# FFN up-projection: a second Strassen-Winograd level for product 2 over pairs of blocks, with its own PSUM banks, sequence and operands

A Trainium2 kernel in Tile, reviewed for correctness before it was run.

## The reference

~~~python
import jax, jax.numpy as jnp
from jax import lax
import numpy as np
D_MODEL = 1024
BATCH = 1
SEQ = 1024
DEPTH = 2
CHUNK = 64
N_META = 16
EPS = 1e-6
GLA_HEADS = 4
GLA_DV = D_MODEL // 2 // GLA_HEADS
GLA_DK = GLA_DV // 2
GLA_LOWRANK = 16
GLA_TAU = 16.0
FOX_DH = 64
FOX_HEADS = D_MODEL // 2 // FOX_DH
Q_BLOCK = 128
FORGET_BIAS_INIT = 4.0
D_FF = 128 * (-(-8 * D_MODEL // (3 * 128)))
CONV_W = 3
GLA_WIDTH = GLA_HEADS * GLA_DV
FOX_WIDTH = FOX_HEADS * FOX_DH
MIX_WIDTH = GLA_WIDTH + FOX_WIDTH
IN_SIZES = (GLA_HEADS * GLA_DK, GLA_HEADS * GLA_DK, GLA_WIDTH, GLA_WIDTH, GLA_LOWRANK,
            FOX_WIDTH, FOX_WIDTH, FOX_WIDTH, FOX_HEADS)
N_IN = sum(IN_SIZES)
kernel_name = "hymba_style_gla_fox_convffn_streaming"
def rms_norm(x, g):
    xf = x.astype(jnp.float32)
    y = xf * lax.rsqrt(jnp.mean(xf * xf, axis=-1, keepdims=True) + EPS)
    return (y * g.astype(jnp.float32)).astype(x.dtype)
def chunk_kv_summary(k, v, log_a):
    log_b = jnp.cumsum(log_a, axis=3)
    log_end = log_b[:, :, :, -1:, :]
    u = jnp.einsum('bhntk,bhntv->bhnkv', k * jnp.exp(log_end - log_b), v)
    return u, jnp.exp(log_end[:, :, :, 0, :])
def gla_chunk_causal(q, k, v, log_a):
    B, L, H, _ = q.shape
    dv = v.shape[-1]
    n_chunks = (L - N_META) // CHUNK
    def split(t):
        t = jnp.transpose(t.astype(jnp.float32), (0, 2, 1, 3))
        d = t.shape[-1]
        return (t[:, :, :N_META].reshape(B, H, 1, N_META, d),
                t[:, :, N_META:].reshape(B, H, n_chunks, CHUNK, d))
    q_m, q_r = split(q)
    k_m, k_r = split(k)
    v_m, v_r = split(v)
    a_m, a_r = split(log_a)
    u_m, _ = chunk_kv_summary(k_m, v_m, a_m)
    s_meta = u_m[:, :, 0]
    u_r, decay_r = chunk_kv_summary(k_r, v_r, a_r)
    def step(s, inp):
        u_c, d_c = inp
        s = d_c[..., None] * s + u_c
        return s, s
    _, states = lax.scan(step, s_meta, (jnp.moveaxis(u_r, 2, 0), jnp.moveaxis(decay_r, 2, 0)))
    states = jnp.moveaxis(states, 0, 2)
    o_m = jnp.einsum('bhtk,bhkv->bhtv', q_m[:, :, 0], s_meta)
    o_r = jnp.einsum('bhntk,bhnkv->bhntv', q_r, states).reshape(B, H, n_chunks * CHUNK, dv)
    o = jnp.concatenate([o_m, o_r], axis=2)
    return jnp.transpose(o, (0, 2, 1, 3))
def forgetting_attention(q, k, v, log_f):
    B, L, H, dh = q.shape
    n_blk = -(-L // Q_BLOCK)
    pad = n_blk * Q_BLOCK - L
    c = jnp.cumsum(log_f.astype(jnp.float32), axis=1)
    c_k = jnp.transpose(c, (0, 2, 1))
    c_q = jnp.pad(c, ((0, 0), (0, pad), (0, 0)), mode='edge')
    q_pad = jnp.pad(q.astype(jnp.float32) * dh ** -0.5, ((0, 0), (0, pad), (0, 0), (0, 0)))
    q_blocks = jnp.moveaxis(q_pad.reshape(B, n_blk, Q_BLOCK, H, dh), 1, 0)
    c_blocks = jnp.moveaxis(jnp.transpose(c_q.reshape(B, n_blk, Q_BLOCK, H), (0, 1, 3, 2)), 1, 0)
    kf = k.astype(jnp.float32)
    vf = v.astype(jnp.float32)
    key_pos = jnp.arange(L)
    def block(inp):
        q_b, c_b, start = inp
        logits = (jnp.einsum('bqhd,bkhd->bhqk', q_b, kf)
                  + c_b[..., None] - c_k[:, :, None, :])
        q_pos = start + jnp.arange(Q_BLOCK)
        logits = jnp.where(key_pos[None, :] <= q_pos[:, None], logits, -jnp.inf)
        return jnp.einsum('bhqk,bkhd->bqhd', jax.nn.softmax(logits, axis=-1), vf)
    out = lax.map(block, (q_blocks, c_blocks, jnp.arange(n_blk) * Q_BLOCK))
    out = jnp.moveaxis(out, 0, 1).reshape(B, n_blk * Q_BLOCK, H, dh)
    return out[:, :L]
def conv_ffn(x, w_up, conv_w, conv_b, w_down):
    h = x @ w_up
    L = h.shape[1]
    hp = jnp.pad(h, ((0, 0), (CONV_W - 1, 0), (0, 0)))
    hc = conv_b
    for j in range(CONV_W):
        hc = hc + hp[:, j:j + L] * conv_w[j]
    u, g = jnp.split(hc, 2, axis=-1)
    return (jax.nn.silu(g) * u) @ w_down
def setup_inputs(seed: int = 0) -> dict:
    key = jax.random.key(seed)
    ks = jax.random.split(key, 16)
    def nrm(k, shape, scale):
        return jax.random.normal(k, shape, jnp.float32) * scale
    return {
        'x': nrm(ks[0], (BATCH, SEQ, D_MODEL), 1.0),
        'meta_tokens': nrm(ks[1], (N_META, D_MODEL), 1.0),
        'attn_norm': 1.0 + nrm(ks[2], (DEPTH, D_MODEL), 0.02),
        'w_in': nrm(ks[3], (DEPTH, D_MODEL, N_IN), D_MODEL ** -0.5),
        'w_alpha_up': nrm(ks[4], (DEPTH, GLA_LOWRANK, GLA_HEADS * GLA_DK), GLA_LOWRANK ** -0.5),
        'b_alpha': nrm(ks[5], (DEPTH, GLA_HEADS * GLA_DK), 0.1),
        'b_forget': FORGET_BIAS_INIT + nrm(ks[6], (DEPTH, FOX_HEADS), 0.5),
        'gla_norm': 1.0 + nrm(ks[7], (DEPTH, GLA_WIDTH), 0.02),
        'fox_norm': 1.0 + nrm(ks[8], (DEPTH, FOX_WIDTH), 0.02),
        'w_out': nrm(ks[9], (DEPTH, MIX_WIDTH, D_MODEL), MIX_WIDTH ** -0.5),
        'ffn_norm': 1.0 + nrm(ks[10], (DEPTH, D_MODEL), 0.02),
        'w_up': nrm(ks[11], (DEPTH, D_MODEL, 2 * D_FF), D_MODEL ** -0.5),
        'conv_w': nrm(ks[12], (DEPTH, CONV_W, 2 * D_FF), CONV_W ** -0.5),
        'conv_b': nrm(ks[13], (DEPTH, 2 * D_FF), 0.02),
        'w_down': nrm(ks[14], (DEPTH, D_FF, D_MODEL), D_FF ** -0.5),
        'final_norm': 1.0 + nrm(ks[15], (D_MODEL,), 0.02),
    }
def reference(x, meta_tokens, attn_norm, w_in, w_alpha_up, b_alpha, b_forget, gla_norm,
              fox_norm, w_out, ffn_norm, w_up, conv_w, conv_b, w_down, final_norm):
    B = x.shape[0]
    meta = jnp.broadcast_to(meta_tokens[None].astype(x.dtype), (B, N_META, D_MODEL))
    h = jnp.concatenate([meta, x], axis=1)
    L = h.shape[1]
    cuts = np.cumsum(IN_SIZES)[:-1].tolist()
    for i in range(DEPTH):
        xn = rms_norm(h, attn_norm[i])
        gq, gk, gv, gr, glr, fq, fk, fv, ff = jnp.split(xn @ w_in[i], cuts, axis=-1)
        log_a = jax.nn.log_sigmoid((glr @ w_alpha_up[i] + b_alpha[i]).astype(jnp.float32)) / GLA_TAU
        o_gla = gla_chunk_causal(gq.reshape(B, L, GLA_HEADS, GLA_DK) * GLA_DK ** -0.5,
                                 gk.reshape(B, L, GLA_HEADS, GLA_DK),
                                 gv.reshape(B, L, GLA_HEADS, GLA_DV),
                                 log_a.reshape(B, L, GLA_HEADS, GLA_DK)).astype(h.dtype)
        o_gla = rms_norm(o_gla, gla_norm[i].reshape(GLA_HEADS, GLA_DV)).reshape(B, L, GLA_WIDTH)
        o_gla = o_gla * jax.nn.silu(gr)
        log_f = jax.nn.log_sigmoid((ff + b_forget[i]).astype(jnp.float32))
        o_fox = forgetting_attention(fq.reshape(B, L, FOX_HEADS, FOX_DH),
                                     fk.reshape(B, L, FOX_HEADS, FOX_DH),
                                     fv.reshape(B, L, FOX_HEADS, FOX_DH), log_f).astype(h.dtype)
        o_fox = rms_norm(o_fox, fox_norm[i].reshape(FOX_HEADS, FOX_DH)).reshape(B, L, FOX_WIDTH)
        h = h + jnp.concatenate([o_gla, o_fox], axis=-1) @ w_out[i]
        h = h + conv_ffn(rms_norm(h, ffn_norm[i]), w_up[i], conv_w[i], conv_b[i], w_down[i])
    return rms_norm(h, final_norm)[:, N_META:]
_drawn_inputs = setup_inputs
def setup_inputs(seed=0):
    import zlib
    import numpy as np
    out = dict(_drawn_inputs(seed))
    spreads = {}
    factors = {'gla_norm': 5.837,
     'fox_norm': 3.224,
     'ffn_norm': 3.241,
     'conv_b': 3.03,
     'final_norm': 2.872}
    for name, (base, spread) in spreads.items():
        noise = np.random.default_rng([zlib.crc32(name.encode()), seed]).standard_normal(out[name].shape)
        drawn = base * np.exp(spread * noise) if base else spread * noise
        out[name] = __import__('jax').numpy.asarray(drawn.astype(out[name].dtype))
    for name, factor in factors.items():
        out[name] = (out[name] * factor).astype(out[name].dtype)
    return out
~~~

## The kernel before

This version passed the check below.

Parts that the change does not touch are left out, as marked.

~~~python
from contextlib import ExitStack
import numpy as np
import concourse.bass as bass
import concourse.tile as tile
from concourse import mybir
from concourse._compat import with_exitstack
from concourse.masks import make_identity
F32 = mybir.dt.float32
F32R = mybir.dt.float32r
BF16 = mybir.dt.bfloat16
AF = mybir.ActivationFunctionType
ALU = mybir.AluOpType
AX = mybir.AxisListType
PSUM = bass.MemoryType.PSUM
DRAM = bass.MemoryType.DRAM
D = 1024
SEQ = 1024
DEPTH = 2
META = 16
T = META + SEQ
KD = D // 128
NFF = 22
EPS = 1e-6
BIG = 3.0e38
CH = [(0, 400), (400, 384), (784, 256)]
CH_LAST = [(8, 392), (400, 384), (784, 256)]
CH_OUT = [(16, 512), (528, 256), (784, 256)]
CTILES = [(0, 4), (4, 7), (7, 9)]
FT, NT, FIRST = 116, 9, 112
CH_FOX = [(0, 344), (344, 348), (692, 348)]
SCORES = [(0, 460), (460, 464), (924, 116)]
P_BUFS = 5
NSLOT = 33
M_GK, M_GQ, M_GV, M_GR, M_REM, M_FQ, M_FK, M_FV, M_WO, M_UP = 0, 2, 4, 8, 12, 13, 17, 21, 25, 33
N_M = M_UP + 2 * NFF
V_AN, V_FN, V_BA, V_CW, V_CB, V_GN, V_XN, V_BF = 0, 8, 16, 18, 150, 194, 198, 202
NV = 203
V_FIN = DEPTH * NV
GROUPS, LAST = (("n", 0, 3), ("s", 3, 8), ("r", 11, 4), ("r", 15, 4)), (19, 3)
HALVES, HALVES_LAST, HALVES_OUT = (0, 520, 520), (8, 524, 516), (16, 528, 512)
AHEAD = 4
NSPLIT = 4
N_DMA_SUM = 5
WARM = 12
class Slots:
    def __init__(self):
        self.free = []
        self.lent = []
    def add(self, pool, n, prefix):
        ids = [(pool, f"{prefix}{i}") for i in range(n)]
        self.free += ids
        return ids
# ... lines 53 to 55 left out
    def get(self, dtype, name, shape=(128, T), first=()):
        id = next((i for i in self.free if i in first), None) or next(i for i in self.free if i not in self.lent)
        self.free.remove(id)
        pool, tag = id
        t = pool.tile(list(shape), dtype, tag=tag, name=name)
        return Slot(t, id)
    def put(self, *slots):
        for s in slots:
            self.free.append(s.id)
class Slot:
    def __init__(self, t, id):
        self.t, self.id = t, id
    def __getitem__(self, i):
        return self.t[i]
class PsumTags:
    def __init__(self, tags):
        self.tags = tags
    def tile(self, shape, dtype, tag, name):
        pool, bufs = self.tags[tag]
        return pool.tile(shape, dtype, tag=tag, name=name, bufs=bufs)
class Work:
    def __init__(self):
        self.q, self.left, self.boxes, self.debt = [], 0.0, [], 0.0
    def after(self, box):
# ... lines 80 to 84 left out
    def run(self, us):
        us += self.debt
        while us > 0 and self.q:
            try:
                c = next(self.q[0])
                us -= c
                self.left -= c
            except StopIteration:
                self.q.pop(0)
        self.debt = us if self.q else 0.0
    def drain(self):
# ... lines 96 to 99 left out
class Kern:
    def __init__(self, ctx, tc, hT0, wm, wd, vec, wau, out):
        self.tc, self.nc, self.ctx = tc, tc.nc, ctx
        self.hT0, self.wm, self.wd, self.wau_d, self.out = hT0, wm, wd, wau, out
        nc = self.nc
        nc.scalar.preload_act_table_set("natural_log_exp_and_others")
        c = ctx.enter_context(tc.tile_pool(name="consts", bufs=1))
        self.vec = c.tile([128, V_FIN + 8], F32, name="vec")
        nc.scalar.dma_start(self.vec[:], vec)
        self.ident = c.tile([128, 128], F32, name="ident")
        make_identity(nc, self.ident[:])
        self.mask = c.tile([128, 128], F32, name="mask")
# ... lines 112 to 114 left out
        self.ones = c.tile([128, 128], F32, name="ones")
        nc.vector.memset(self.ones[:], 1.0)
        self.wp = ctx.enter_context(tc.tile_pool(name="w", bufs=3))
        self.slots = Slots()
        self.slots.add(ctx.enter_context(tc.tile_pool(name="slots", bufs=1)), NSLOT, "s")
        dp = ctx.enter_context(tc.tile_pool(name="dr", bufs=1, space=DRAM))
        self.hd = [dp.tile([128, T], F32, name=f"hd{k}") for k in range(KD)]
        self.mixd = [dp.tile([128, T], F32, name=f"mixd{k}") for k in range(KD)]
        self.ogd = [dp.tile([128, T], F32, name=f"ogd{k}") for k in range(4)]
        self.hm = [dp.tile([128, T], F32, name=f"hm{k}") for k in range(KD)]
        self.actd = [dp.tile([128, T], F32, name=f"actd{j}") for j in range(NFF)]
        self.cd = dp.tile([8, T], F32, name="cd")
        self.later = []
        self.att = self.mixing = False
    def v(self, lyr, off, i=0, rows=slice(None)):
        o = lyr * NV + off + i
        return self.vec[rows, o:o + 1]
    def weights(self, src, slots=None, keep=None):
# ... lines 133 to 135 left out
        if slots:
            HI, LO = slots
        for k0 in range(0, nk, 4):
            n = min(4, nk - k0)
            raw = self.wp.tile([128, 4, 128], F32, tag="raw", name="raw", bufs=4)
# ... lines 141 to 143 left out
            elif keep:
                hi, lo = (keep[0].tile([128, 4, 128], F32R, tag=t, name="keep", bufs=b) for t, b in keep[1][k0 // 4])
            else:
                hi = self.wp.tile([128, 4, 128], F32R, tag="hi", name="hi")
                lo = self.wp.tile([128, 4, 128], F32R, tag="lo", name="lo")
# ... lines 149 to 154 left out
    def narrow_weights(self, src):
        nc = self.nc
        parts = []
        for k0 in range(0, src.shape[1], 4):
            raw = self.wp.tile([128, 4, 128], F32, tag="raw", name="raw", bufs=4)
            nc.sync.dma_start(raw[:], src[:, k0:k0 + 4, :])
            both = self.wp.tile([128, 4, 128], F32R, tag="hi", name="both")
# ... lines 162 to 166 left out
    def stream(self, tiles):
        ahead = None
        for i, (src, f) in enumerate(tiles):
            w = ahead if ahead is not None else self.weights(src)
            ahead = self.weights(tiles[i + 1][0]) if i + 1 < len(tiles) else None
            f(w)
    def mm3(self, ps, w, x, c0, n, first, last, more=False):
        nc = self.nc
        (wh, wl), (xh, xl) = w, x
# ... lines 176 to 182 left out
    def unit(self, pp, box, src, ks, xs, c0, n, evac, before=None):
# ... lines 184 to 193 left out
        ps = pp.tile([128, 512], F32, tag="mm", name="mm")
# ... lines 195 to 200 left out
        yield 3 * mm_us(n)
    def add_tile(self, work, pp, src, xs, chunks, evac, ks=range(KD), w=None, before=None, slots=None):
        box = {"src": src, "work": work, "slots": slots}
        if w is not None:
# ... lines 205 to 208 left out
    def dense3(self, pp, w, xs, chunks, evac):
        pss = [pp.tile([128, 512], F32, tag="mm", name="mm") for _ in chunks]
        K = len(w)
# ... lines 212 to 215 left out
        for (c0, n), ps in zip(chunks, pss):
            evac(ps[:, :n], c0, n)
    def rsqrt(self, out, v, y0, a, pin=False, scale=1.0):
        nc = self.nc
        if pin:
# ... lines 221 to 242 left out
    def norm_square(self, nm, h, c0, n, add=None):
# ... lines 244 to 249 left out
        else:
            sq = nm["tp"].tile([128, nm.get("width", 400)], F32, tag="sq", name="sq", bufs=2)
            nc.scalar.activation(sq[:, :n], h, AF.Square)
            (add or nc.gpsimd).tensor_tensor(out=acc, in0=acc, in1=sq[:, :n], op=ALU.add)
    def norm_scale(self, nm, pp, c0, n, tag="mm"):
        nc = self.nc
        r = nm["r"][:, c0:c0 + n]
        if c0 not in nm["done"]:
            nm["done"].add(c0)
            ps = pp.tile([128, 512], F32, tag=tag, name="ssq")
# ... lines 260 to 264 left out
            vv = tp.tile([128, w], F32, tag="vv", name="vv", bufs=1)
            y0 = tp.tile([128, w], F32, tag="y0", name="y0", bufs=1)
            a = tp.tile([128, w], F32, tag="ra", name="ra", bufs=1)
# ... lines 268 to 270 left out
        return r
    def split(self, hi, lo, src, scale=None):
        nc = self.nc
        if scale is None:
# ... lines 275 to 287 left out
    def head(self, tiles, pp, nm, feed):
# ... lines 289 to 295 left out
        for j, (c0, n) in enumerate(CH):
            for t, (src, evac) in enumerate(tiles):
# ... lines 298 to 311 left out
                ps = pp.tile([128, 512], F32, tag=tags[i % 5], name="mm")
# ... lines 313 to 335 left out
    def gla_products(self, lyr, p, gp, pp, nm, g):
# ... lines 337 to 342 left out
        g["gvm"] = gvm = gp.tile([META, 2, 128], F32, tag="gvm", name="gvm", bufs=2)
# ... lines 344 to 350 left out
        def ev_v(hh):
            def ev(ps, c0, n):
                vt = gp.tile([128, 400], F32, tag="vt", name="vt", bufs=3)
# ... lines 354 to 356 left out
        W = lambda m: self.wm[lyr, m]
        return [(W(M_GK + p), ev_k), (W(M_GV + 2 * p), ev_v(0)), (W(M_GV + 2 * p + 1), ev_v(1)), (W(M_GQ + p), ev_q)]
    def gv_store(self, gv, gvm, hh):
        nc = self.nc
        def st(t0, nt, src, meta):
            if meta:
                nc.vector.tensor_copy(gvm[:, hh, :], src)
# ... lines 364 to 366 left out
    def to_natural(self, pp, src, c0, n, store):
        nc = self.nc
        t0, t1 = CTILES[[c for c, _ in CH].index(c0)]
        tr = pp.tile([128, 4, 128], F32, tag="tr", name="tr")
# ... lines 371 to 379 left out
    def gla_decay(self, lyr, p, gp, pp, g):
        nc = self.nc
        rem, gk = g["rem"], g["gk"]
        A = gp.tile([128, T], F32, tag="A", name="A")
        B = gp.tile([128, T], F32, tag="B", name="B")
        for c0, n in CH:
            z = pp.tile([128, 512], F32, tag="S", name="z")
# ... lines 387 to 397 left out
        g["dec"] = dec = gp.tile([128, 16], F32, tag="dec", name="dec", bufs=2)
# ... lines 399 to 401 left out
    def gla_steps(self, lyr, p, gp, pp, g, fill):
        nc = self.nc
        gk, gq, gv, gvm, dec = g["gk"], g["gq"], g["gv"], g["gvm"], g["dec"]
        S = None
        tail = []
        for (c0, n), (t0, t1) in zip([(0, META), (META, 384)] + CH[1:], [(0, 1), (1, 4)] + CTILES[1:]):
            nt = t1 - t0
            rows = META if t0 == 0 else 128
            kd = gp.tile([128, 3, 128], F32, tag="kd", name="kd", bufs=2)
            tr = pp.tile([128, 4, 128], F32, tag="tr", name="tr")
# ... lines 412 to 417 left out
            o = [pp.tile([128, 4, 128], F32, tag=("av", "tr")[hh], name="o") for hh in range(2)]
            us = []
            ub = {}
            for j, r0, r1, c in chunks:
                if r0 not in ub:
                    ub[r0] = pp.tile([128, 4, 128], F32, tag="S", name="u")
# ... lines 424 to 431 left out
            for u, (j, r0, r1, c) in zip(us, chunks):
                Sn = gp.tile([128, 128], F32, tag="St", name="St", bufs=8)
# ... lines 434 to 438 left out
                S = Sn
# ... lines 440 to 447 left out
            for hh in range(2):
                ps = o[hh][:rows, :nt, :]
                sq = gp.tile([128, 3, 128], F32, tag="osq", name="osq")
                nc.scalar.activation(sq[:rows, :nt, :], ps, AF.Square)
                vv = gp.tile([128, 3], F32, tag="ovv", name="ovv", bufs=2)
# ... lines 453 to 455 left out
                y0 = gp.tile([128, 3], F32, tag="oy", name="oy", bufs=2)[:rows, :nt]
                a = gp.tile([128, 3], F32, tag="oa", name="oa", bufs=2)[:rows, :nt]
                self.rsqrt(y0, vv[:rows, :nt], y0, a)
                on = gp.tile([128, 3, 128], F32, tag="on", name="on", bufs=2)
# ... lines 460 to 463 left out
            for hh in range(2):
                tr = pp.tile([128, 4, 128], F32, tag="tr", name="tr")
                for j in range(nt):
                    nc.tensor.transpose(tr[:, j, :rows], ons[hh][:rows, j, :], self.ident[:rows, :rows])
                og = gp.tile([128, 384], F32, tag="og", name="og", bufs=2)
# ... lines 469 to 473 left out
    def fox_products(self, lyr, p, work, sp, pp, nm, q, w=None):
# ... lines 475 to 482 left out
        q["Vm"] = Vm = self.vmp.tile([FT, 2, 2, 64], F32R, tag="Vm", name="Vm", bufs=2)
        lo, hi = slice(0, 64), slice(64, 128)
        def ev_q(ps, c0, n):
            cs = slice(c0, c0 + n)
            t = sp.tile([128, 400 if self.vt_bufs == 3 else 348], F32, tag="vt", name="qt", bufs=self.vt_bufs)[:, :n]
# ... lines 488 to 493 left out
        def ev_k(ps, c0, n):
            cs = slice(c0, c0 + n)
            t = sp.tile([128, 400 if self.vt_bufs == 3 else 348], F32, tag="vt", name="kt", bufs=self.vt_bufs)[:, :n]
# ... lines 497 to 503 left out
        def natural(vt, c0, n):
            t0 = 3 * [c for c, _ in CH_FOX].index(c0)
            tr = pp.tile([128, 4, 128], F32, tag="tr", name="tr")
# ... lines 507 to 515 left out
        def ev_v(ps, c0, n):
            vt = sp.tile([128, 400 if self.vt_bufs == 3 else 348], F32, tag="vt", name="vt", bufs=self.vt_bufs)
# ... lines 518 to 524 left out
    def gr_products(self, lyr, h, work, ap, pp, nm, dst=None):
        nc = self.nc
        def ev(ps, c0, n):
            og = ap.tile([128, 348], F32, tag="gog", name="gog", bufs=2)
            nc.sync.dma_start(og[:, :n], self.ogd[h][:, c0:c0 + n])
            e = ap.tile([128, 348], F32, tag="ge", name="ge", bufs=1)
            x = ap.tile([128, 348], F32, tag="vt", name="gx", bufs=self.vt_bufs)[:, :n]
            nc.vector.tensor_tensor(out=x, in0=ps, in1=nm["r"][:, c0:c0 + n], op=ALU.mult)
            e, og = e[:, :n], og[:, :n]
            y = ap.tile([128, 348], F32, tag="gy", name="gy", bufs=1)[:, :n]
# ... lines 535 to 552 left out
    def fox_scores(self, e, i, q, cb, den, ap, pp):
# ... lines 554 to 557 left out
        m = ap.tile([128, 3], F32, tag="m", name="m", bufs=4)
        Ss = []
        for c0, n in SCORES:
# ... lines 561 to 564 left out
            S = pp.tile([128, 512], F32, tag="S", name="S")
# ... lines 566 to 574 left out
        d3 = den if nch == 1 else ap.tile([128, 3], F32, tag="d3", name="d3", bufs=4)
        for ci, (S, n) in enumerate(Ss):
            if ci < 2:
                P = ap.tile([128, 4 * FT], F32, tag="P", name="P", bufs=P_BUFS)
            else:
                P = ap.tile([FT, FT], F32, tag="Ps", name="Ps", bufs=2)
# ... lines 581 to 586 left out
    def fox_transposes(self, i, ci, P, PT, qoff, pp):
# ... lines 588 to 590 left out
        tr = pp.tile([128, 4, 128], F32, tag="S" if ci == 2 else "tr", name="tr")
# ... lines 592 to 603 left out
    def fox_av(self, e, tiles, q, PT, avs, pp, part):
        nc = self.nc
        if part == 0:
            PT["av"] = pp.tile([128, 256], F32, tag="av", name="av")
# ... lines 608 to 628 left out
    def fox_fold(self, tiles, avs, den, ap, pp):
# ... lines 630 to 632 left out
        fo = pp.tile([128, 2, 2, 2, 64], F32, tag="S", name="fo")
# ... lines 634 to 638 left out
        f = ap.tile([128, 2, 2, 64], F32, tag="ff", name="ff", bufs=1)
        nc.scalar.copy(f[:rows, :nt], fo[:rows, :nt, :, 0])
        nc.vector.tensor_tensor(out=f[:rows, :nt], in0=fo[:rows, :nt, :, 1], in1=f[:rows, :nt], op=ALU.add)
        on = sq = ap.tile([128, 2, 2, 64], F32, tag="fon", name="fon", bufs=1)
        nc.scalar.activation(sq[:rows, :nt], f[:rows, :nt], AF.Square)
        vv, d2, y0, a = (ap.tile([128, 2, 2], F32, tag=f"f{x}", name=f"f{x}", bufs=2)[:rows, :nt] for x in "vdya")
# ... lines 645 to 654 left out
    def fox_store(self, lyr, p, tiles, on, ap, pp, mix):
        nc = self.nc
        n = FT * (len(tiles) - 1) + self.rows_of(tiles[-1])
        tr = pp.tile([128, 4, 128], F32, tag="S", name="tr")
# ... lines 659 to 667 left out
        st = ap.tile([128, 2 * FT], F32, tag="fst", name="fst", bufs=1)
        nc.scalar.mul(st[:, :n], trf[:, :n], self.v(lyr, V_XN, p))
        nc.gpsimd.dma_start(self.mixd[4 + p][:, c0:c0 + n], st[:, :n])
    def fox(self, lyr, ap, pp, qs, plan, mix3):
# ... lines 672 to 678 left out
        work, p_next = plan(-1), 0
        def at(slot, kind, f):
            due.setdefault((slot, kind), []).append(f)
        def run(slot, kind):
            for f in due.pop((slot, kind), ()):
                f()
        for n in range(len(steps) + 8):
# ... lines 686 to 694 left out
            if n < len(steps):
# ... lines 696 to 707 left out
                if e == 0 and ti == len(tiles) - 1:
                    state[p, g] = {"den": ap.tile([128, 2, 2], F32, tag="den", name="den", bufs=3)}
# ... lines 710 to 732 left out
    def fox_schedule(self, lyr, at, n, p, e, ti, i, tiles, Ps, st, q, ap, pp, mix3):
        PT = st[e]
        def T_(ci, P):
            def f():
                if ti == len(tiles) - 1 and ci == 0:
                    for key in range(2):
                        PT[key] = ap.tile([FT, 2, 4, 2 * FT], F32R, tag=f"PT{key}", name=f"PT{key}", bufs=1)
                    if i == NT - 1:
                        PT[2] = ap.tile([FT, 2, FT], F32R, tag="PT2", name="PT2", bufs=1)
# ... lines 742 to 749 left out
        def av(ci):
            def f():
                if e == 0 and ci == 0:
                    one = len(tiles) == 1
                    st["avs"] = ap.tile([128, 2, FT if one else 2 * FT], F32, tag="av1" if one else "avs",
# ... lines 755 to 766 left out
    def warm(self, pp):
        for i in range(WARM):
            ps = pp.tile([128, 512], F32, tag="S", name="warm")
            self.nc.tensor.matmul(ps[:, :128], self.ones[:], self.ones[:], start=True, stop=True)
    def attention(self, lyr, nm, hsrc, chunks, feed):
        tc, nc, s = self.tc, self.nc, self.slots
        with tc.tile_pool(name=f"aps{lyr}", bufs=2, space=PSUM, reuse_waits="tile") as pp2, \
                tc.tile_pool(name=f"aps1{lyr}", bufs=1, space=PSUM, reuse_waits="tile") as pp1, \
                tc.tile_pool(name=f"vm{lyr}", bufs=2, reuse_waits="tile") as self.vmp:
# ... lines 776 to 780 left out
            with tc.tile_pool(name=f"gla{lyr}", bufs=1, reuse_waits="tile") as gp:
                nm["tp"] = gp
                fd = feed(self.wm[lyr, M_REM])
                self.reset = gp.tile([128, T], BF16, name="reset")
# ... lines 785 to 787 left out
                wau = gp.tile([96, 256], F32, name="wau")
                nc.gpsimd.dma_start(wau[:], self.wau_d[:, lyr, :])
                self.wz = wz = gp.tile([96, 256], F32R, name="wz")
                rz = gp.tile([96, T], F32R, tag="rem", name="rz")
                rem = gp.tile([128, T], F32, tag="B", name="rem")
                lc = gp.tile([128, T], F32, tag="A", name="lc")
                lr = slice(32, 40)
                def ev_rem(ps, c0, n):
                    r = self.norm_scale(nm, pp, c0, n)
                    t = gp.tile([40, 400], F32, tag="rt", name="rt", bufs=2)[:, :n]
# ... lines 798 to 834 left out
            with tc.tile_pool(name=f"att{lyr}", bufs=2, reuse_waits="tile") as ap, \
                    tc.tile_pool(name=f"lent{lyr}", bufs=1, reuse_waits="tile") as lp:
                s.lent = s.add(lp, 2, f"a{lyr}_")
                box = {}
                KORD = (4, 5, 0, 1, 2, 3, 6)
                def plan(p):
# ... lines 841 to 854 left out
                    elif p == 4:
# ... lines 856 to 863 left out
                        own = box["own"] = [s.get(F32R, "wl", (128, KD, 128)) for _ in range(2)]
                        boxes = [{"src": self.wm[lyr, M_WO + m], "work": w, "slots": own if m % 2 else None}
                                 for m in range(NSPLIT)]
                        boxes[0]["w"] = box["wo"]["w"]
                        w.boxes += boxes
                        def split(j):
                            c0, n = CH[j]
                            for k in KORD:
                                self.split(mix[k][0][:, c0:c0 + n], mix[k][1][:, c0:c0 + n], land[k][:, c0:c0 + n])
                            for m in range(NSPLIT):
                                nc.gpsimd.dma_start(hT[m][:, c0:c0 + n], hsrc[m][:, c0:c0 + n])
                        split(2)
                        boxes[1]["w"] = self.weights(boxes[1]["src"], own)
                        def ev(m):
                            def f(ps, c0, n):
                                h = hT[m][:, c0:c0 + n]
                                nc.vector.tensor_tensor(out=h, in0=ps, in1=h, op=ALU.add)
                            return f
                        before = {(1, 2): lambda: split(1), (1, 1): lambda: split(0)}
                        for m, j in [(m, j) for j in (2, 1, 0) for m in (0, 1)] + [(m, j) for m in (2, 3) for j in (2, 1, 0)]:
                            c0, n = chunks[j]
# ... lines 885 to 887 left out
                self.fox(lyr, ap, pp, qs, plan, lambda: box["mix"][KD - 1])
                s.put(*box["own"])
                box["hT"].append(s.get(F32, "h7"))
            for m in range(NSPLIT, KD):
                nc.sync.dma_start(box["hT"][m][:, chunks[0][0]:T], hsrc[m][:, chunks[0][0]:T])
                s.drop(s.lent)
                s.lent = []
        self.att = self.mixing = False
        return box["mix"], box["hT"]
    def up_operand(self, lyr, j, p, fw, raws, odd):
        if (j, p) in ((2, 1), (2, 2), (3, 2), (4, 2)):
            src = fw.tile([128, 4, 128], F32, tag="raw2", name="raw2")
            self.nc.sync.dma_start(src[:], self.wm[lyr, M_UP + 2 * j][:, 4 * p - 4:4 * p, :])
            return self.up_split(src, fw, odd)
        return self.block_operand(self.wm[lyr, M_UP + 2 * j], self.wm[lyr, M_UP + 2 * j + 1], 4, j, p, fw, raws, odd, j < N_DMA_SUM)
    def block_operand(self, u, g, nk, j, p, fw, raws, odd, by_dma=False):
        nc = self.nc
        if j not in raws:
            q = raws[j] = {}
            for name, src, k0, own in (("A11", u, 0, True), ("A21", g, 0, False), ("A22", g, nk, False), ("A12", u, nk, True)):
                q[name] = self.wp.tile([128, 4, 128], F32, tag="raw", name="raw", bufs=4) if own else \
                    fw.tile([128, 4, 128], F32, tag="raw2", name="raw2")
                nc.sync.dma_start(q[name][:, :nk, :], src[:, k0:k0 + nk, :])
            if by_dma:
                q["S1"] = fw.tile([128, 4, 128], F32, tag="raw2", name="raw2")
                nc.sync.dma_start(q["S1"][:], g[:, 0:4, :])
                nc.gpsimd.dma_start(q["S1"][:], g[:, 4:8, :], accum_op=ALU.add)
        q = raws[j]
        def combine(out, a, b, op):
            if out not in q:
                q[out] = fw.tile([128, 4, 128], F32, tag="raw2", name="raw2")
            nc.vector.tensor_tensor(out=q[out][:, :nk, :], in0=q[a][:, :nk, :], in1=q[b][:, :nk, :], op=op)
        if p == 6:
            if "S1" not in q:
                combine("S1", "A21", "A22", ALU.add)
            combine("S2", "S1", "A11", ALU.subtract)
        elif p == 7:
            combine("A21", "A11", "A21", ALU.subtract)
        elif p == 3:
            combine("A12", "A12", "S2", ALU.subtract)
        src = q[{1: "A11", 2: "A12", 3: "A12", 4: "A22", 5: "S1", 6: "S2", 7: "A21"}[p]]
        return self.up_split(src, fw, odd, nk)
    def up_split(self, src, fw, odd, nk=4):
        nc = self.nc
        pool, x = (fw, "2") if odd else (self.wp, "")
        hi = pool.tile([128, 4, 128], F32R, tag="hi" + x, name="hi", bufs=3)
        lo = pool.tile([128, 4, 128], F32R, tag="lo" + x, name="lo", bufs=3)
        nc.scalar.copy(hi[:, :nk, :], src[:, :nk, :])
        nc.vector.tensor_tensor(out=lo[:, :nk, :], in0=src[:, :nk, :], in1=hi[:, :nk, :].bitcast(F32), op=ALU.subtract)
        return [(hi[:, k, :], lo[:, k, :]) for k in range(nk)]
    def ffn_up(self, lyr, mix, hT, pp, fw, halves, o0, during_last):
        nc, s = self.nc, self.slots
        W = halves[2]
        n = W // 2
        sl = [slice(c, c + W) for c in halves[:2]]
        gain = lambda k: self.v(lyr, V_FN, k)
        bank2 = lambda name, i: pp.tile([128, 2, 512], F32, tag=f"p{i}", name=name, bufs=1)
        used = lambda ps: ps[:, :, :n]
        two = lambda ap: ap.rearrange("p (a b) -> p a b", b=n)
        half = lambda slot, i: slot.t[:, i, :W]
        half_slot = lambda name: s.get(F32, name, (128, 2, 520))
        X = {}
        def operand(x):
            X[x] = [[s.get(F32R, f"x{x}", (128, 2, 520)) for _ in range(2)] for _ in range(2)]
        def put(x, k, src, lo=None):
            hi_, lo_ = (X[x][i][k // 2].t[:, k % 2, :W] for i in range(2))
            nc.scalar.copy(hi_, src)
            (lo or nc.vector).tensor_tensor(out=lo_, in0=src, in1=hi_.bitcast(F32), op=ALU.subtract)
        seq = [(j, p) for j in range(3) for p in (2, 1)] + [(j, p) for p in (6, 7, 4, 5, 3) for j in range(2)]
        seq.insert(9, (3, 2))
        seq.insert(12, (4, 2))
        seq += [(2, 6), (2, 5), (2, 7), (3, 1), (2, 4), (2, 3)]
        for j in range(3, NFF - 1):
            seq += ([(j, 2)] if j > 4 else []) + [(j, 6), (j, 5), (j, 7), (j + 1, 1), (j, 4), (j, 3)]
        seq += [(NFF - 1, p) for p in (6, 5, 7, 2, 4, 3)]
        def place(j, p):
            if p == 1:
                return 3 if j == 2 else j % 2
            if p == 2:
                return 2 if j < 5 else 3
            return 0 if j == 1 else 2
        raws, ops = {}, []
        def ensure(i):
            while len(ops) < min(i + AHEAD + 1, len(seq)):
                ops.append(self.up_operand(lyr, *seq[len(ops)], fw, raws, len(ops) % 2))
        acc, sq = s.get(F32, "r"), half_slot("sq")
        tmp = [half_slot("nt") for _ in range(2)]
        gt, dd = half_slot("gt"), [half_slot("dd") for _ in range(2)]
        orders = [(4, 0, 5, 1, 6, 2, 7, 3), (0, 4, 1, 5, 2, 6, 3, 7)]
        diff = lambda k: half(dd[k // 2], k % 2)
# ... lines 978 to 987 left out
        def first_operand(k):
            h = hT[k][:, sl[0]]
            nc.vector.scalar_tensor_tensor(out=h, in0=h, scalar=gain(k), in1=acc[:, sl[0]], op0=ALU.mult, op1=ALU.mult)
            put(1 + k // 4, k % 4, h)
        turn = {1: (), 3: (4, 5), 4: (6,), 5: (7, 0), 6: (1,), 7: (2, 3)}
        def wout(i, h):
            m = orders[h][i]
# ... lines 995 to 1061 left out
        def make_n4():
            operand(4)
            for k in range(4):
                x = highk[k][:, t0]
                nc.vector.tensor_tensor(out=x, in0=x, in1=lowk[k][:, t0], op=ALU.subtract)
                put(4, k, x)
        def make_t1():
            operand(5)
            for k in range(4):
                x, y = highk[k][:, t1], lowk[k][:, t0]
                nc.vector.scalar_tensor_tensor(out=x, in0=x, scalar=gain(4 + k), in1=acc[:, t1], op0=ALU.mult, op1=ALU.mult)
                nc.vector.tensor_tensor(out=y, in0=x, in1=y, op=ALU.subtract)
                put(5, k, y)
            s.put(acc, *lowk)
# ... lines 1076 to 1078 left out
                put(3, k, highk[k][:, t1])
            s.put(*highk)
        before = {1: second_half, 2: make_t2, 7: make_t3, 8: make_n4, 11: make_t1, 14: make_b22}
        st = {}
        def conv(hb, idx):
            t = s.get(F32, "cv")
            cw = lambda i: self.v(lyr, V_CW, 44 * i + idx)
# ... lines 1086 to 1090 left out
                                               op0=ALU.mult, op1=ALU.add)
            s.put(hb)
            return t
        def evacuate(j, p):
            q = st[j]
            add = lambda out, ps: nc.vector.tensor_tensor(out=two(out), in0=used(ps), in1=two(out), op=ALU.add)
            copy = lambda out, bank="a": nc.scalar.copy(two(out), used(q[bank]))
            if p in (1, 2):
                bank = "a" if p == 1 else "y"
                if "u" in q:
                    add(q["u"][:, t0], q[bank])
                else:
                    q["u"] = s.get(F32, "hu")
                    copy(q["u"][:, t0], bank)
            elif p == 6:
                copy(q["u"][:, t1])
            elif p == 7:
                q["g"] = s.get(F32, "hg")
                copy(q["g"][:, t1])
            elif p == 4:
                copy(q["g"][:, t0])
            elif p == 3:
                add(q["u"][:, t1], q["x"])
                u, g = conv(q["u"], j), conv(q["g"], j + NFF)
                uo, go = u[:, o0:T], g[:, o0:T]
                nc.scalar.activation(go, go, AF.Silu)
                if j == NFF - 1:
                    self.preload = self.tc.keep_in_program_order(
                        nc.scalar.preload_act_table_set("natural_log_exp_and_others"))
                nc.vector.tensor_tensor(out=uo, in0=uo, in1=go, op=ALU.mult)
                nc.gpsimd.dma_start(self.actd[j][:, o0:T], uo)
                s.put(u, g)
                del st[j]
            q.setdefault("done", set()).add(p)
            if p in (5, 7) and {5, 7} <= q["done"]:
                add(q["g"][:, t1], q["x"])
        for i, (j, p) in enumerate(seq):
            ensure(i)
            if i in before:
                before[i]()
            q = st.setdefault(j, {})
            bank, first = {2: "y", 5: "x", 3: "x"}.get(p, "a"), p in (1, 2, 5)
            if first:
                q[bank] = bank2("up", place(j, p))
            ps, w = q[bank], ops[i]
            ops[i] = None
            for k in range(4):
                hi_, lo_ = (X[p][e][k // 2].t[:, k % 2, :] for e in range(2))
                for c in range(2):
                    self.mm3(ps[:, c, :n], w[k], (hi_, lo_), c * n, n, first and k == 0, k == 3, not first)
            evacuate(j, p)
            if j == NFF - 1:
                for x in X.pop(p):
                    s.put(*x)
                during_last(p)
    def prepare(self, halves, acts, X):
        nc, s = self.nc, self.slots
        W = halves[2]
        own = slice(halves[0], T)
        get = lambda name, dt=F32: s.get(dt, name, (128, 2, 520))
        ahead = []
        def load_act(j):
            t = s.get(F32, "st")
            nc.sync.dma_start(t[:, own], self.actd[j][:, own])
            return t
        def load(j0, m, h):
            t = get("st")
            for i in range(m):
                nc.sync.dma_start(t[:, i, :W], self.actd[j0 + i][:, halves[h]:halves[h] + W])
            return t
        loads = []
        for kind, g0, ng in GROUPS + (("r",) + LAST,):
            if kind != "s":
                loads += [(1, lambda j=j: load_act(j)) for j in range(g0, g0 + ng)]
                continue
            nk = ng // 2
            for k0 in range(0, nk, 2):
                m = min(2, nk - k0)
                loads += [(4, lambda j=g0 + k0, m=m, nk=nk: [load(i, m, h) for i in (j, j + nk) for h in range(2)])]
        size = lambda: loads[0][0] if loads else 0
# ... lines 1171 to 1175 left out
        for kind, g0, ng in GROUPS + (("r",) + LAST,):
# ... lines 1177 to 1190 left out
            for k0 in range(0, nk, 2):
                m = min(2, nk - k0)
                def put(p, src):
# ... lines 1194 to 1197 left out
                    X[g0][p].append(([hi, lo] if m == 2 else [hi], h, l))
                def tt(out, a, b, op):
                    nc.vector.tensor_tensor(out=out[:, :m, :W], in0=a[:, :m, :W], in1=b[:, :m, :W], op=op)
                yield m
# ... lines 1202 to 1234 left out
    def down_blocks(self, lyr, g0, ng, X, pp, fw, halves, after):
# ... lines 1236 to 1241 left out
        NP = KD // 2
# ... lines 1243 to 1249 left out
        def ensure(i):
            while len(ops) < min(i + 1, len(seq)):
                j, p = seq[len(ops)]
                ops.append(self.block_operand(wd(2 * j), wd(2 * j + 1), nk, j, p, fw, raws, len(ops) % 2))
        def evacuate(j, p):
            q = st[j]
            add = lambda out, ps: nc.vector.tensor_tensor(out=two(out), in0=ps[:, :pieces, :n], in1=two(out), op=ALU.add)
# ... lines 1257 to 1280 left out
        def run():
            for i, (j, p) in enumerate(seq):
# ... lines 1283 to 1285 left out
                if begins:
                    place = {1: j % 2, 2: 3, 5: 2}[p]
                    q[bank] = pp.tile([128, 2, 512], F32, tag=f"p{place}", name="down", bufs=1)
# ... lines 1289 to 1305 left out
    def ffn_down(self, lyr, pp, fw, halves, acts, X, ids):
# ... lines 1307 to 1321 left out
        def plain(kind, g0, ng, m, w, nxt):
# ... lines 1323 to 1329 left out
            for h in range(2):
                ps = pp.tile([128, 2, 512], F32, tag=f"p{(2 * m + h) % 4}", name="down", bufs=1)
# ... lines 1332 to 1389 left out
    def down_last(self, lyr, hT, pp, dchunks, acts, at_end, es):
# ... lines 1391 to 1400 left out
        for c0, n in dchunks:
            for m in range(KD):
                ps = pp.tile([128, 512], F32, tag="mm", name="mm")
# ... lines 1404 to 1408 left out
                if final and c0 + n == T and m >= KD // 2:
                    sq = nxt["tp"].tile([128, 256], F32, tag="sql", name="sql", bufs=4)[:, :n]
# ... lines 1411 to 1429 left out
        return nxt
    def final(self, nm, hT, pp, c0, n, pool=3):
        nc = self.nc
        r = self.norm_scale(nm, pp, c0, n)
# ... lines 1434 to 1447 left out
    def run(self):
        tc, nc, s = self.tc, self.nc, self.slots
        nm = self.norm_begin(None, lambda k: self.v(0, V_AN, k))
        def feed(src):
# ... lines 1452 to 1458 left out
            return {"w": w, "load": load,
                    "split": lambda j: [self.norm_split(nm, k, *part(j, k)) for k in range(KD)],
                    "square": lambda j: [self.norm_square(nm, *part(j, k), nc.vector if j == 0 or (j == 1 and k % 2) else None) for k in range(KD)],
                    "end": lambda: s.put(*land)}
        hsrc = [self.hT0[k] for k in range(KD)]
        for lyr in range(DEPTH):
            last = lyr == DEPTH - 1
            chunks = CH_LAST if last else CH
            mix, hT = self.attention(lyr, nm, hsrc, chunks, feed)
            o0 = CH_OUT[0][0] if last else 0
            dch = CH_OUT if last else CH
            acts, X = {}, {g0: {p: [] for p in range(1, 8)} for kind, g0, _ in GROUPS if kind == "s"}
            halves = HALVES_OUT if last else HALVES
            self.prep = self.prepare(halves, acts, X)
            self.need = next(self.prep)
            with tc.tile_pool(name=f"ffn{lyr}", bufs=1, reuse_waits="tile") as fp, \
                    tc.manual_schedule(engines={mybir.EngineType.PE}):
                ids = s.add(fp, 6, f"e{lyr}_")
                with tc.tile_pool(name=f"ups{lyr}", bufs=1, space=PSUM, reuse_waits="tile") as pp, \
                        tc.tile_pool(name=f"up{lyr}", bufs=7, reuse_waits="tile") as fw:
                    tail, down = self.ffn_down(lyr, pp, fw, halves, acts, X, ids)
                    self.ffn_up(lyr, mix, hT, pp, fw, HALVES_LAST if last else HALVES, o0, tail)
                    hT = down()
                with tc.tile_pool(name=f"dps{lyr}", bufs=8, space=PSUM, reuse_waits="tile") as pp, \
                        tc.tile_pool(name=f"down{lyr}", bufs=1, reuse_waits="tile") as dp:
                    ids += s.add(dp, 3 if last else 4, f"d{lyr}_")
                    def at_end():
                        s.drop([i for i in s.free if i in ids])
                        if not last:
                            n = self.norm_begin(dp, lambda k: self.v(lyr + 1, V_AN, k))
                        else:
# ... lines 1490 to 1497 left out
@with_exitstack
def kernel_body(ctx: ExitStack, tc: tile.TileContext, hT0, wm, wd, vec, wau, out):
    Kern(ctx, tc, hT0, wm, wd, vec, wau, out).run()
def layout(x, meta_tokens, attn_norm, w_in, w_alpha_up, b_alpha, b_forget, gla_norm, fox_norm, w_out,
           ffn_norm, w_up, conv_w, conv_b, w_down, final_norm):
    hT0 = np.concatenate([meta_tokens, x[0]], axis=0).T.reshape(KD, 128, T)
    gq, gk, gv, gr, glr, fq, fk, fv, ff = np.split(w_in, np.cumsum([256, 256, 512, 512, 16, 512, 512, 512]), axis=2)
    zero = lambda n: np.zeros((DEPTH, D, n), w_in.dtype)
    rem = np.concatenate([glr, zero(16), ff, zero(88)], axis=2)
    up = w_up.reshape(DEPTH, D, 2, NFF, 128).transpose(0, 1, 3, 2, 4).reshape(DEPTH, D, 2 * NFF * 128)
    cols = np.concatenate([gk, gq, gv, gr, rem, fq, fk, fv, w_out, up], axis=2)
    wm = cols.reshape(DEPTH, KD, 128, N_M, 128).transpose(0, 3, 2, 1, 4)
    wd = w_down.reshape(DEPTH, NFF, 128, KD, 128).transpose(0, 3, 2, 1, 4)
    vec = np.zeros((128, V_FIN + 8), w_in.dtype)
    for l in range(DEPTH):
        b = l * NV
# ... lines 1514 to 1524 left out
_OUTS = [((KD, 128, SEQ), 'float32')]
def kernel(**inputs):
# ... lines 1527 to 1531 left out
    for name, a in layout(**{k: np.asarray(v) for k, v in inputs.items()}).items():
        a = np.ascontiguousarray(a)
        arrays[f"in_{name}_dram"] = a
        args.append(nc.dram_tensor(f"in_{name}_dram", a.shape, mybir.dt.from_np(a.dtype), kind="ExternalInput").ap())
    for i, (shape, dtype) in enumerate(_OUTS):
        dt = mybir.dt.from_np(np.dtype(dtype))
        args.append(nc.dram_tensor(f"out_{i}_dram", shape, dt, kind="ExternalOutput").ap())
# ... lines 1539 to 1544 left out
~~~

## The change

The up-projection already computes each (u, g) block with seven Winograd products. The change pairs blocks j and j+1 from `FIRST_SUB` on and computes their two product-2 matmuls together as a nested Winograd scheme: seven half-size products instead of eight, saving TensorE time. The moving operands `Y` are built once, during blocks 4 and 5, from the split halves of `X[2]`. `PsumLast` hands the two banks of `p3` to the small accumulators `s0` and `s1`, then gives them back for the down-projection.

~~~diff
--- before.py
+++ after.py
@@ -38,10 +38,12 @@
 V_FIN = DEPTH * NV
 GROUPS, LAST = (("n", 0, 3), ("s", 3, 8), ("r", 11, 4), ("r", 15, 4)), (19, 3)
 HALVES, HALVES_LAST, HALVES_OUT = (0, 520, 520), (8, 524, 516), (16, 528, 512)
 AHEAD = 4
+SUB = 20
 NSPLIT = 4
 N_DMA_SUM = 5
+FIRST_SUB = 6
 WARM = 12
 class Slots:
     def __init__(self):
         self.free = []
@@ -72,8 +74,27 @@
         self.tags = tags
     def tile(self, shape, dtype, tag, name):
         pool, bufs = self.tags[tag]
         return pool.tile(shape, dtype, tag=tag, name=name, bufs=bufs)
+class PsumLast:
+    def __init__(self, tc, pool, name):
+        self.tc, self.pool, self.name, self.n, self.own = tc, pool, name, 0, None
+    def turn(self):
+        self.close()
+        self.own = self.tc.tile_pool(name=f"{self.name}_{self.n}", bufs=1, space=PSUM, reuse_waits="tile")
+        self.last = self.own.__enter__()
+        self.n += 1
+    def close(self):
+        if self.own is not None:
+            self.own.__exit__(None, None, None)
+            self.own = None
+    def tile(self, shape, dtype, tag, name, bufs):
+        return (self.pool if tag in ("p0", "p1", "p2") else self.last).tile(shape, dtype, tag=tag, name=name, bufs=bufs)
+    def __enter__(self):
+        self.turn()
+        return self
+    def __exit__(self, *e):
+        self.close()
 class Work:
     def __init__(self):
         self.q, self.left, self.boxes, self.debt = [], 0.0, [], 0.0
     def after(self, box):
@@ -898,10 +919,30 @@
         if (j, p) in ((2, 1), (2, 2), (3, 2), (4, 2)):
             src = fw.tile([128, 4, 128], F32, tag="raw2", name="raw2")
             self.nc.sync.dma_start(src[:], self.wm[lyr, M_UP + 2 * j][:, 4 * p - 4:4 * p, :])
             return self.up_split(src, fw, odd)
-        return self.block_operand(self.wm[lyr, M_UP + 2 * j], self.wm[lyr, M_UP + 2 * j + 1], 4, j, p, fw, raws, odd, j < N_DMA_SUM)
-    def block_operand(self, u, g, nk, j, p, fw, raws, odd, by_dma=False):
+        src = lambda j: (self.wm[lyr, M_UP + 2 * j], self.wm[lyr, M_UP + 2 * j + 1], 4, j)
+        if p > SUB:
+            self.block_raws(*src(j), fw, raws)
+            self.block_raws(*src(j + 1), fw, raws)
+            return self.sub_operand(raws[j], raws[j + 1], p - SUB, fw, odd)
+        return self.block_operand(*src(j), p, fw, raws, odd, j < N_DMA_SUM)
+    def sub_operand(self, q, r, m, fw, odd):
+        A, B = q["A12"], r["A12"]
+        lo, hi = slice(0, 2), slice(2, 4)
+        tt = lambda out, a, b, op: self.nc.vector.tensor_tensor(out=out, in0=a, in1=b, op=op)
+        if m == 6:
+            q["s"] = fw.tile([128, 4, 128], F32, tag="raw2", name="raw2")
+            tt(q["s"][:, lo, :], B[:, lo, :], B[:, hi, :], ALU.add)
+            tt(q["s"][:, hi, :], q["s"][:, lo, :], A[:, lo, :], ALU.subtract)
+        elif m == 7:
+            tt(q["s"][:, lo, :], A[:, lo, :], B[:, lo, :], ALU.subtract)
+        elif m == 3:
+            tt(q["s"][:, hi, :], A[:, hi, :], q["s"][:, hi, :], ALU.subtract)
+        src, at = {1: (A, lo), 2: (A, hi), 3: (q.get("s"), hi), 4: (B, hi), 5: (q.get("s"), lo),
+                   6: (q.get("s"), hi), 7: (q.get("s"), lo)}[m]
+        return self.up_split(src[:, at, :], fw, odd, 2)
+    def block_raws(self, u, g, nk, j, fw, raws, by_dma=False):
         nc = self.nc
         if j not in raws:
             q = raws[j] = {}
             for name, src, k0, own in (("A11", u, 0, True), ("A21", g, 0, False), ("A22", g, nk, False), ("A12", u, nk, True)):
@@ -911,8 +952,11 @@
             if by_dma:
                 q["S1"] = fw.tile([128, 4, 128], F32, tag="raw2", name="raw2")
                 nc.sync.dma_start(q["S1"][:], g[:, 0:4, :])
                 nc.gpsimd.dma_start(q["S1"][:], g[:, 4:8, :], accum_op=ALU.add)
+    def block_operand(self, u, g, nk, j, p, fw, raws, odd, by_dma=False):
+        nc = self.nc
+        self.block_raws(u, g, nk, j, fw, raws, by_dma)
         q = raws[j]
         def combine(out, a, b, op):
             if out not in q:
                 q[out] = fw.tile([128, 4, 128], F32, tag="raw2", name="raw2")
@@ -923,10 +967,10 @@
             combine("S2", "S1", "A11", ALU.subtract)
         elif p == 7:
             combine("A21", "A11", "A21", ALU.subtract)
         elif p == 3:
-            combine("A12", "A12", "S2", ALU.subtract)
-        src = q[{1: "A11", 2: "A12", 3: "A12", 4: "A22", 5: "S1", 6: "S2", 7: "A21"}[p]]
+            combine("S2", "A12", "S2", ALU.subtract)
+        src = q[{1: "A11", 2: "A12", 3: "S2", 4: "A22", 5: "S1", 6: "S2", 7: "A21"}[p]]
         return self.up_split(src, fw, odd, nk)
     def up_split(self, src, fw, odd, nk=4):
         nc = self.nc
         pool, x = (fw, "2") if odd else (self.wp, "")
@@ -956,11 +1000,15 @@
         seq = [(j, p) for j in range(3) for p in (2, 1)] + [(j, p) for p in (6, 7, 4, 5, 3) for j in range(2)]
         seq.insert(9, (3, 2))
         seq.insert(12, (4, 2))
         seq += [(2, 6), (2, 5), (2, 7), (3, 1), (2, 4), (2, 3)]
-        for j in range(3, NFF - 1):
+        for j in range(3, FIRST_SUB):
             seq += ([(j, 2)] if j > 4 else []) + [(j, 6), (j, 5), (j, 7), (j + 1, 1), (j, 4), (j, 3)]
-        seq += [(NFF - 1, p) for p in (6, 5, 7, 2, 4, 3)]
+        for j in range(FIRST_SUB, NFF, 2):
+            m = lambda i: (j, SUB + i)
+            seq += [m(1), m(2), (j, 6), m(6), (j + 1, 1), m(5), (j, 7), (j, 5), m(7), (j, 4), m(3), (j, 3)]
+            seq += [m(4), (j + 1, 6), (j + 1, 5), (j + 1, 7)] + ([(j + 2, 1)] if j + 2 < NFF else [])
+            seq += [(j + 1, 4), (j + 1, 3)]
         def place(j, p):
             if p == 1:
                 return 3 if j == 2 else j % 2
             if p == 2:
@@ -1078,9 +1126,9 @@
             for k in range(4):
                 put(3, k, highk[k][:, t1])
             s.put(*highk)
         before = {1: second_half, 2: make_t2, 7: make_t3, 8: make_n4, 11: make_t1, 14: make_b22}
-        st = {}
+        st, building = {}, []
         def conv(hb, idx):
             t = s.get(F32, "cv")
             cw = lambda i: self.v(lyr, V_CW, 44 * i + idx)
             nc.scalar.activation(t[:, o0:T], hb[:, o0:T], AF.Identity, scale=cw(2), bias=self.v(lyr, V_CB, idx))
@@ -1090,9 +1138,41 @@
                 nc.vector.scalar_tensor_tensor(out=o, in0=hb[:, a - 2 + i:T - 2 + i], scalar=cw(i), in1=o,
                                                op0=ALU.mult, op1=ALU.add)
             s.put(hb)
             return t
+        Y = {}
+        def second_level():
+            at0, at1 = slice(0, n), slice(n, W)
+            t = [half_slot("t") for _ in range(2)]
+            def whole(i):
+                return lambda: nc.vector.tensor_tensor(out=t[i].t[:, :, :W], in0=X[2][0][i].t[:, :, :W].bitcast(F32),
+                                                       in1=X[2][1][i].t[:, :, :W].bitcast(F32), op=ALU.add)
+            b11, b12, b21, b22 = (x.t[:, :, at] for x in t for at in (at0, at1))
+            def make(m, out, a, b, op):
+                def f():
+                    nc.vector.tensor_tensor(out=out, in0=a, in1=b, op=op)
+                def g():
+                    Y[m] = y = s.get(F32R, f"y{m}", (128, 4, 260))
+                    self.split(y.t[:, 0:2, :n], y.t[:, 2:4, :n], out)
+                return [f, g]
+            return [whole(0), whole(1), *make(7, b12, b22, b12, ALU.subtract), *make(6, b11, b12, b11, ALU.add),
+                    *make(5, b22, b22, b11, ALU.subtract), *make(4, b21, b21, b11, ALU.subtract),
+                    lambda: s.put(*t)]
+        def sub_moving(m):
+            if m in Y:
+                return [(Y[m].t[:, k, :], Y[m].t[:, 2 + k, :]) for k in range(2)], 0
+            i, c0 = {1: (0, 0), 2: (1, 0), 3: (1, n)}[m]
+            return [(X[2][0][i].t[:, k, :], X[2][1][i].t[:, k, :]) for k in range(2)], c0
+        def sub_evacuate(j, m):
+            bank = sub_bank(m)
+            to, c = {1: (j, 0), 2: (j, 0), 6: (j, 1), 3: (j, 1), 5: (j + 1, 1), 7: (j + 1, 1), 4: (j + 1, 0)}[m]
+            o = st[to]["u"][:, halves[0] + c * n:halves[0] + c * n + n]
+            nc.vector.tensor_tensor(out=o, in0=st[j]["s"][bank][:, :n], in1=o, op=ALU.add)
+        sub_bank = lambda m: 0 if m in (1, 6, 7, 4) else 1
         def evacuate(j, p):
+            if p > SUB:
+                sub_evacuate(j, p - SUB)
+                return
             q = st[j]
             add = lambda out, ps: nc.vector.tensor_tensor(out=two(out), in0=used(ps), in1=two(out), op=ALU.add)
             copy = lambda out, bank="a": nc.scalar.copy(two(out), used(q[bank]))
             if p in (1, 2):
@@ -1119,17 +1199,44 @@
                         nc.scalar.preload_act_table_set("natural_log_exp_and_others"))
                 nc.vector.tensor_tensor(out=uo, in0=uo, in1=go, op=ALU.mult)
                 nc.gpsimd.dma_start(self.actd[j][:, o0:T], uo)
                 s.put(u, g)
-                del st[j]
+                if "s" not in q:
+                    del st[j]
             q.setdefault("done", set()).add(p)
             if p in (5, 7) and {5, 7} <= q["done"]:
                 add(q["g"][:, t1], q["x"])
         for i, (j, p) in enumerate(seq):
             ensure(i)
             if i in before:
                 before[i]()
+            if (j, p) == (4, 6):
+                building = second_level()
+            if j in (4, 5) and (j, p) != (4, 1) and building:
+                building.pop(0)()
+            if p == SUB + 1:
+                while building:
+                    building.pop(0)()
             q = st.setdefault(j, {})
+            if p > SUB:
+                m = p - SUB
+                if m == 1:
+                    if j == FIRST_SUB:
+                        pp.turn()
+                    q["s"] = [pp.tile([128, 512], F32, tag=f"s{b}", name="sub", bufs=1) for b in range(2)]
+                xs, c0 = sub_moving(m)
+                first = m in (1, 2, 5)
+                for k in range(2):
+                    self.mm3(q["s"][sub_bank(m)][:, :n], ops[i][k], xs[k], c0, n, first and k == 0, k == 1, not first)
+                ops[i] = None
+                evacuate(j, p)
+                if (j, m) == (NFF - 2, 4):
+                    for x in X.pop(2):
+                        s.put(*x)
+                    s.put(*Y.values())
+                    pp.turn()
+                    during_last(2)
+                continue
             bank, first = {2: "y", 5: "x", 3: "x"}.get(p, "a"), p in (1, 2, 5)
             if first:
                 q[bank] = bank2("up", place(j, p))
             ps, w = q[bank], ops[i]
@@ -1473,10 +1580,11 @@
             self.need = next(self.prep)
             with tc.tile_pool(name=f"ffn{lyr}", bufs=1, reuse_waits="tile") as fp, \
                     tc.manual_schedule(engines={mybir.EngineType.PE}):
                 ids = s.add(fp, 6, f"e{lyr}_")
-                with tc.tile_pool(name=f"ups{lyr}", bufs=1, space=PSUM, reuse_waits="tile") as pp, \
-                        tc.tile_pool(name=f"up{lyr}", bufs=7, reuse_waits="tile") as fw:
+                with tc.tile_pool(name=f"up{lyr}", bufs=7, reuse_waits="tile") as fw, \
+                        tc.tile_pool(name=f"ups{lyr}", bufs=1, space=PSUM, reuse_waits="tile") as up, \
+                        PsumLast(tc, up, f"last{lyr}") as pp:
                     tail, down = self.ffn_down(lyr, pp, fw, halves, acts, X, ids)
                     self.ffn_up(lyr, mix, hT, pp, fw, HALVES_LAST if last else HALVES, o0, tail)
                     hT = down()
                 with tc.tile_pool(name=f"dps{lyr}", bufs=8, space=PSUM, reuse_waits="tile") as pp, \
~~~

## The check

The check is the build for the chip, then a run in the instruction-level simulator with its race detector on. The run must end, and the outputs must be finite and agree with the reference within bounds. The ways it can end:

A. it passes
B. a data race: two accesses to the same memory (SBUF, PSUM or DRAM) that nothing orders, a PSUM bank conflict among them
C. a semaphore race: a wait that different increments can meet, or an increment or clear that is not ordered with a wait and can change what the wait sees
D. deadlock or hang: instructions wait on each other for ever, whether the build finds the cycle, the simulator stops, or the run times out
E. NaN or inf turns up in an output or on the way
F. wrong values: finite, but they differ from the reference by more than the check allows
G. a read of memory that was never written or still holds another tile's data, or an access out of bounds
H. the build refuses the kernel: no space, an operand or instruction that the hardware rules do not allow, or a check of the builder such as low-precision accumulation
I. the chip stops the program with an error

## The review, before the run

**Algebra.** The stationary side takes a11, a12 from block j's `A12` and a21, a22 from block j+1's.
- m=6 makes S1 = a21+a22 and S2 = S1−a11. m=7 makes a11−a21, and m=3 makes a12−S2.
- The sequence is 1, 2, 6, 5, 7, 3, 4. S1 is therefore split before m=7 overwrites `s[lo]`, and S2 before m=3 overwrites `s[hi]`.

The moving side is T3 = b22−b12, T2 = T3+b11, T1 = b22−T2, and Y4 = b21−T2, which is the negated T4. Plain addition is then right for C21.

Bank 0 holds P1, then +P6, +P7, +P4. Bank 1 holds P2, then restarts with P5, then +P3. `sub_evacuate` gives:
- C11 = P1 + P2
- C12 = (P1+P6) + (P5+P3)
- C22 = P5 + (P1+P6+P7)
- C21 = the final bank 0

All four are correct.

**Order of `u`.** `st[j]["u"]` exists from (j,1) in the previous group. `st[j+1]["u"]` exists from (j+1,1), which precedes m5, m7 and m4. Products m1, m2, m6 and m3 precede (j,3), and m4 precedes (j+1,3), so `conv` sees complete data. `if "s" not in q: del st[j]` keeps the accumulators for m4. First-level order 6, 7, 5 is covered by the `{5, 7} <= q["done"]` test.

**PSUM.**
- p0, p1, p2 take six banks. The last pool takes two, either as `p3` or as `s0`+`s1`: eight in all.
- From j=6 on nothing in the up sequence asks for `p3`, since `place` gives j%2 or 2. (5,2) is evacuated before the first `turn()`, and m4 before the second.
- `s0` and `s1` are separate banks, so a `first` matmul in one cannot clear the other's written bits. m5 restarts bank 1 only after m2's evacuation, which is a tracked dependence.
- The last pool is innermost when closed, because `PsumLast` is entered last.
- Visible `pp.tile` calls in this scope all pass `bufs`, which `PsumLast.tile` requires.

**Weight slots.**
- `raw` (4): at m1 the live tiles are `A11` and `A12` of j and j+1, exactly four. Block j−1's tiles had their last use at (j−1,7) and (j−1,3), both earlier.
- `raw2` (7): m1 leaves four live, (j,6) makes six, and `s` at m6 makes seven. (j,7), (j,5), (j,4), m3 and (j,3) then bring it down to two. At (j+2,1) it is four. This is tight but no deadlock.
- Writing A12−S2 into `S2` preserves `A12`. `S2` has no other reader after p=3.
- Operand lookahead is five against 3+3 hi/lo tiles, as before.

**SBUF slots.** There are 33+6 = 39. X takes 28 and Y takes 4. The blocks in flight need at most 4 (u, g, one `cv`, the next u), so the steady peak is 36. While building, at (6,1): 28+2+4+u5+g5+u6 = 37. `building` has 11 steps, and 12 iterations from (4,6) serve it.

**Shapes.** Y is (128,4,260) with n = 260 or 258. Only `:n` is written and only `:n` is read. `sub_moving` offsets 0 and n stay inside W = 2n. `X[2]` is not modified after it is made.

**Numerics.** hi+lo reconstructs the operand almost to fp32, and one extra Winograd level on one product of seven adds little error.

**Least trusted place.** `during_last` is called in a new order: 1, 2, 6, 5, 7, 4, 3. Its body is not shown.
- From p=2 on, slots held by X and blocks in flight are the same as, or fewer than, at the same call number before, and activation 20 is already stored.
- At (21,1) nine slots are free where there were twelve, and two gets (`hg`, `cv`) follow before anything is returned. Preparing the three-activation group would probably leave about three slots, because the next load needs four.
- If the hidden tail took more, `Slots.get` would run dry at build. If it asked for `p3` before the second `turn()`, PSUM would overflow.

Chances: A 76, B 4, C 1, D 5, E 1, F 4, G 2, H 6, I 1.

Forecast: A

## The result

The version passed the check. It also gave the right result on a Trainium2 chip.

## Why

The version passed the check and was right on the chip. No variant was run, so each slip below is a deduction from the code and was not run.

**Accumulator banks.** Products 1, 6, 7 and 4 share `s0`. Products 2, 5 and 3 share `s1`, as `sub_bank` says.
- The order m1, m2, m6, m5, m7, m3, m4 reads each partial sum at the point where it equals what the output needs. `s0` serves P1, P1+P6, P1+P6+P7 and then the last sum with P4. `s1` serves P2, then P5, then P5+P3.
- `first = m in (1, 2, 5)` restarts exactly where a new sum begins. The Trainium skill's PSUM page says a restart clears the written bits of the whole bank, so `s0` and `s1` need different banks. Each is a full `[128, 512]` fp32 bank.
- Moving m2 to between m5 and m3 would put P2 in the place of P5 in the sum with P3. Leaving 5 out of `first` would add P2 to P5. Both would give finite wrong values.

**Sign of product 4.** The operand is built as `make(4, b21, b21, b11, ALU.subtract)`. By then `b11` holds T2, so the operand is b21−T2 and the plain add in `sub_evacuate` is right. Swapping the inputs would flip that term.

**In-place weight sums.** The tile `q["s"]` holds S1 in its low half and S2 in its high half.
- m5's split of S1 is issued before m7 overwrites `lo`. m6's split of S2 is issued before m3 overwrites `hi`.
- Tile orders each overwrite after the read issued before it. Putting m7 before m5 in `seq` would feed a11−a21 to product 5.
- In the printed order every sub-product that reads an `A12` is issued before that block's p=3. Writing the p=3 result into `S2` is therefore not what saves the value.

**Weight slots.** Tag `raw` has 4 buffers, and at m1 the `A11` and `A12` of both blocks fill all four. Block j−1's last readers, at (j−1,7) and (j−1,3), come earlier in `seq`. Tag `raw2` has 7, and m6 reaches seven: `A21` and `A22` of both blocks, `S1`, `S2` and `s`. The next `raw2` tiles come at (j+1,6), when two are left. One more `raw2` tile at m6 would have needed a slot whose readers are issued later.

**Moving operands.** `y{m}` has shape (128, 4, 260). That is 1040 elements, exactly `T`, the width of a slot. `second_level` has eleven steps and twelve trips can take one. The loop at `p == SUB + 1` drains any that remain. Without that drain, a later start than (4,6) could leave some `Y[m]` missing, and `sub_moving` would then raise a `KeyError`.

**Pair state.** m4 comes after (j,3) but reads `st[j]["s"]`. The test `if "s" not in q: del st[j]` keeps it. An unconditional delete would fail when the kernel is built.

**PSUM pools.** `p0` to `p2` take six banks and the last pool takes two. From j=6 on, `place` gives no 3 in `seq`. The second `pp.turn()` stands before `during_last(2)`, so the tail finds `p3` available from then on.

**End of the sequence.** The release of `X[2]` moved to the m4 of the pair 20 and 21, after every product that reads it. The calls of `during_last` now run 1, 2, 6, 5, 7, 4, 3. By count nine slots are free at the first of them, where there were twelve. The pass shows that the tail fits.

**Not settled.** How near the tail came to the limits of slots and banks depends on lines left out. So does how `mm3` turns its flags into start bits. Whether moving `fw` outside the PSUM pools was required is not shown. No timing is shown.

## On a chip

Here the chip was run and gave the right result, so what stays open is mostly speed, for which nothing is shown. The design reads partial sums in `s0` and `s1` between accumulating matmuls; the Trainium skill's PSUM page says hardware allows this when the read is synchronised, and the chip result agrees.

## The review in hindsight

The forecast was right. The deciding step was working out the bank contents product by product ("Bank 0 holds P1, then +P6, +P7, +P4. Bank 1 holds P2, then restarts with P5, then +P3") and matching them to the four outputs, with the sign of the fourth moving operand checked. The counts of four `raw` and seven `raw2` tiles then closed the likeliest deadlock, and the slot counts of 36 and 37 out of 39 hold up on recounting.

Two points were left thin. Under shapes it compared only `n` with 260 and did not multiply out (128, 4, 260) to see that it fills a slot of width `T` exactly. The line "Writing A12−S2 into `S2` preserves `A12`" is true, but the review did not add that in the printed order no sub-product reads `A12` after that block's p=3, so nothing depends on it.

The place it trusted least, the reordered `during_last` calls, rested on lines left out. Its estimate of "about three slots" remaining is neither confirmed nor refuted by the pass.

## What to carry to other kernels

When products share an accumulator and are read between steps, write down the bank's content after each product in issue order and match every evacuation to the formula, restarts and signs included. When operands are overwritten in place, list the readers issued before each overwrite. When blocks are paired, recount live tiles per tag at the busiest product against the buffer count, and check what state of the first block must outlive its own last step.
